# Two-layer trunk: pooling and gated convolution, then multi-head attention

A Trainium2 kernel in raw Bass, and a series of changes to it. Each change is traced through the code, then its result is given.

The sync engine streams 49 weight units through the four slots of `raw`. Units outside `NATIVE` are split by the scalar engine into `w_hi` and by the vector engine into `w_lo`, each with three slots, and the tensor engine multiplies the parts into PSUM banks. Layer 0 builds a pooled branch `ya` and a convolution branch `yb` that is centred and normalised; layer 1 is attention with a softmax. Every engine runs its own program, and counting semaphores such as `hi_cut`, `lo_cut`, `unit_done`, `sq_ready` and `rms_sum` order them. `YP`, the pooled output, shares its bytes with `SQ`, the buffer of squares, which is written both before the pooling and after it.

## The inputs

The reference program's inputs, by name, type and shape:

~~~text
x: float32 [1, 256, 1024]
norm0_g: float32 [1, 1024]
w_in0: float32 [1, 1024, 5120]
pool_w: float32 [1, 4, 256, 256]
pool_scale: float32 [1, 1024]
conv_w: float32 [1, 31, 1024]
conv_b: float32 [1, 1024]
cnorm_g: float32 [1, 1024]
cnorm_b: float32 [1, 1024]
w_out0: float32 [1, 2048, 1024]
norm1_g: float32 [1, 1024]
w_in1: float32 [1, 1024, 4096]
q_norm_g: float32 [1, 64]
k_norm_g: float32 [1, 64]
w_out1: float32 [1, 1024, 1024]
~~~

## The kernel

This version passes the check below. Parts that the changes do not touch are left out, as marked.

~~~python
from contextlib import ExitStack
import concourse.bass as bass
from concourse import mybir
F32 = mybir.dt.float32
F32R = mybir.dt.float32r
ALU = mybir.AluOpType
ACT = mybir.ActivationFunctionType
AX_X = mybir.AxisListType.X
P = 128
S = 256
D = 1024
KD = D // P
TT = S // P
HEADS, DH = 16, 64
TAPS = 31
PAD = TAPS - 1
EPS = 1e-6
UNIT = 2048
UC = UNIT // KD
WINDOWS = (2, 4, 8, 16)
APAD = 16
FAR = 1.0e30
BG = [2 * i for i in range(4)]
BV = [2 * i + 1 for i in range(4)]
A = [8 + g for g in range(4)]
ZB = [12 + i for i in range(4)]
PW = 16
ZA = [17 + i for i in range(4)]
OA = [21 + i for i in range(4)]
OB = [25 + i for i in range(4)]
Z1 = [29 + i for i in range(4)]
KU = [33 + 3 * j for j in range(4)]
QU = [34 + 3 * j for j in range(4)]
VU = [35 + 3 * j for j in range(4)]
O1 = [45 + i for i in range(4)]
NU = 49
NATIVE = frozenset((0, 3, 5, 7, 9, 11, 13, 15, 17, 19))
WARM = 20
RAW = 4
CUT = 3
G0, PS, CB, CG, CBETA, G1 = (8 * i for i in range(6))
GQ, GK = 48, 49
CW = 50
NV = CW + KD * TAPS
IC = 0
DIST = IC + 4 * 15
IDN = DIST + 384
QSC = IDN + P
NC = QSC + KD
def cut_index(n):
    return sum(1 for m in range(n) if m not in NATIVE)
CUTS = [n for n in range(NU) if n not in NATIVE]
STEPS = 24
CUT_HI_AT, CUT_LO_AT = 2, 5
SUM_AT, NORM_AT = 0, 4
KT_AT, QT_AT = 15, STEPS + 1
def head_steps(j):
    gap, to_turn, to_values, first = (6, 7, 10, 4) if j < 3 else (4, 6, 9, 3)
    scores = [gap * i + first for i in range(4)]
    return scores, [s + to_turn for s in scores], [s + to_values for s in scores]
def taps_in_slot(n):
    return 18 if n in (A[1] + 1, A[3] + 1) else 11
CONV_GROUPS = ((0, 1), (2, 3), (4, 5, 6))
CONV_PE = 7
CONV_CUT = 16
CONV_ORDER = [(c, k) for group in CONV_GROUPS for k in range(1, TAPS) for c in group]
EARLY = (BG[0], BV[0]), (Z1[0], Z1[1])
def hybrid_trunk(nc, xT, w, vec, const, out):
    with ExitStack() as ctx:
        def sb(name, shape, dt=F32):
            return ctx.enter_context(nc.sbuf_tensor(name, shape, dt))
        def sem(name):
            return ctx.enter_context(nc.semaphore(name))
        raw = sb("raw", [P, RAW, UNIT])
        w_hi = sb("w_hi", [P, CUT, UNIT], F32R)
        w_lo = sb("w_lo", [P, CUT, UNIT], F32R)
        X = sb("X", [P, KD, S])
        H = sb("H", [P, KD, S])
        h_hi = sb("h_hi", [P, KD, S], F32R)
        h_lo = sb("h_lo", [P, KD, S], F32R)
        ya_hi = sb("ya_hi", [P, KD, S], F32R)
        ya_lo = sb("ya_lo", [P, KD, S], F32R)
        yb_hi = sb("yb_hi", [P, KD, S], F32R)
        yb_lo = sb("yb_lo", [P, KD, S], F32R)
        root = sb("root", [P, S])
        rinv = sb("rinv", [P, S])
        V_ = sb("params", [P, NV])
        C_ = sb("consts", [P, NC])
        ones = sb("ones", [P, P])
        eps = sb("eps", [P, 1])
        primed = sb("primed", [P, 8])
        mhalf = sb("mhalf", [P, 8])
        qscale = sb("qscale", [P, KD])
        ident = C_[:, IDN:IDN + P]
        dist = C_[:, DIST:DIST + 384]
        scratch = sb("scratch", [P, 12800])
        at = 0
        def part(n):
            nonlocal at
            v = scratch[:, at:at + n]
            at += n
            return v
        U = part(KD * (PAD + S)).rearrange("p (c t) -> p c t", c=KD)
        V = part(KD * S).rearrange("p (c t) -> p c t", c=KD)
        SZ = part(2 * KD * S).rearrange("p (c t) -> p c t", c=2 * KD)
        YP = part(KD * S).rearrange("p (c t) -> p c t", c=KD)
        SG = part(2 * S)
        AP = part(2 * (APAD + S)).rearrange("p (c t) -> p c t", c=2)
        W1 = part(2 * (APAD + S)).rearrange("p (c t) -> p c t", c=2)
        W2 = part(2 * (APAD + S)).rearrange("p (c t) -> p c t", c=2)
        FX = part(2 * 15).rearrange("p (c t) -> p c t", c=2)
        assert at <= 12800
        SQ = YP
        diag = SZ[:, 0:KD, :].rearrange("p c t -> p (c t)").rearrange("p (k m) -> p k m", m=P)
        at = 0
        SZ1 = part(KD * S).rearrange("p (c t) -> p c t", c=KD)
        qT = part(4 * S).rearrange("p (b c t) -> p b c t", b=2, c=2)
        kT = part(4 * S).rearrange("p (b c t) -> p b c t", b=2, c=2)
# ... lines 119 to 132 left out
        bank = [ctx.enter_context(nc.psum_tensor(f"bank{i}", [P, 512], F32)) for i in range(8)]
        TR, SC, PV = bank[4], (bank[5], bank[6]), bank[7]
# ... lines 135 to 149 left out
        sz_ready, yp_ready = sem("sz_ready"), sem("yp_ready")
        ya_ready, yahi_ready, yalo_ready = sem("ya_ready"), sem("yahi_ready"), sem("yalo_ready")
        first_tap, tap = sem("first_tap"), sem("tap")
        mean_sum, centred, normed, swished = sem("mean_sum"), sem("centred"), sem("normed"), sem("swished")
        yb_ready, ybhi_ready, yblo_ready = sem("yb_ready"), sem("ybhi_ready"), sem("yblo_ready")
        bank_closed, x_updated = sem("bank_closed"), sem("x_updated")
# ... lines 156 to 164 left out
        def column(c, n=1):
            return V_[:, c:c + n]
        def halves(t, slot, half):
            return t[:, slot, half * (UNIT // 2):(half + 1) * (UNIT // 2)]
        @block.sync
        def _(sp):
            for i in range(2):
                sp.dma_start(X[:, 4 * i:4 * i + 4, :], xT[:, 4 * i:4 * i + 4, :]).then_inc(x_in[i], 16)
            for n in range(NU):
                m = n - RAW
                if m >= 0:
                    if m in NATIVE:
                        sp.wait_ge(unit_done, m + 1)
                    else:
                        sp.wait_ge(lo_cut, 2 * cut_index(m) + 2)
                sp.dma_start(raw[:, n % RAW, :], w[n, :, :]).then_inc(raw_in[n % RAW], 16)
# ... lines 181 to 187 left out
        def _(pool):
            nc.gpsimd.memset(ones[:, :], 1.0 / D).then_inc(ones_set, 1)
            nc.gpsimd.memset(eps[:, :], EPS).then_inc(ones_set, 1)
            nc.gpsimd.memset(mhalf[:, :], -0.5).then_inc(pads_set, 1)
            nc.gpsimd.memset(U[:, :, 0:PAD], 0.0).then_inc(pads_set, 1)
# ... lines 193 to 195 left out
            pool.wait_ge(pads_set, 3)
            nc.gpsimd.tensor_tensor(qscale[:, :], C_[:, QSC:QSC + KD], column(GQ).to_broadcast([P, KD]),
                                    ALU.mult).then_inc(qs_set, 1)
            for a, b in ((0, CONV_CUT), (CONV_CUT, TAPS)):
                pool.wait_ge(qs_set, 1)
                if a:
                    pool.wait_ge(conv_done, 1)
                w0 = CW + TAPS * CONV_PE
                nc.gpsimd.tensor_tensor(diag[:, 0:b - a, :], ident.unsqueeze(1).to_broadcast([P, b - a, P]),
                                        V_[:, w0 + a:w0 + b].unsqueeze(2).to_broadcast([P, b - a, P]),
                                        ALU.mult).then_inc(diag_ready, 1)
            for r in range(8):
                pool.wait_ge(qk_ss, r + 1)
                nc.gpsimd.tensor_scalar(sr[:, r % 2, :], ss[:, r % 2, :], EPS, None, ALU.add).then_inc(qk_sr, 1)
                pool.wait_ge(qk_sr, r + 1)
                nc.gpsimd.tensor_tensor(si[:, r % 2, :], sr[:, r % 2, :], mhalf[:, :], ALU.pow).then_inc(qk_si, 1)
        @block.scalar
        def _(act):
            def cut_hi(n):
                if n >= NU or n in NATIVE:
                    return
                s = cut_index(n)
                act.wait_ge(raw_in[n % RAW], 16 * (n // RAW + 1))
                if s >= CUT:
                    act.wait_ge(unit_done, CUTS[s - CUT] + 1)
                for half in range(2):
                    nc.scalar.copy(halves(w_hi, s % CUT, half), halves(raw, n % RAW, half)).then_inc(hi_cut, 1)
            def square(group, m, source):
                nc.scalar.activation(SQ[:, 2 * m:2 * m + 2, :], source[:, 2 * m:2 * m + 2, :], ACT.Square).then_inc(sq_ready, 1)
            def take_root(source, n):
                act.wait_ge(rms_sum, n)
                nc.scalar.activation(root[:, :], source[:, 0:S], ACT.Sqrt, bias=eps[:, 0:1]).then_inc(root_ready, 1)
            primings = 0
            def prime(func):
                nonlocal primings
                nc.scalar.activation(primed[:, primings:primings + 1], eps[:, :], func)
                primings += 1
            def high_h(step, m):
                act.wait_ge(h_ready, 4 * step + m + 1)
                to = h_hi if step % 2 else ya_hi
                nc.scalar.copy(to[:, 2 * m:2 * m + 2, :], H[:, 2 * m:2 * m + 2, :]).then_inc(hhi_ready, 1)
            def late_gate(layer, i, dst, func, done):
                act.wait_ge(late, 2 * layer + i + 1)
                nc.scalar.activation(dst, dst, func).then_inc(done, 1)
            act.dma_start(V_[:, :], vec).then_inc(vec_in, 16)
            act.wait_ge(ones_set, 2)
            prime(ACT.Sqrt)
            for m in range(4):
                if m % 2 == 0:
                    act.wait_ge(x_in[m // 2], 16)
                square(0, m, X)
            for m in range(4):
                high_h(0, m)
            cut_hi(1)
            take_root(bank[4], 1)
            prime(ACT.Sigmoid)
            cut_hi(2)
            for m in range(4):
                high_h(1, m)
            late_gate(0, 0, SG[:, :], ACT.Sigmoid, sig_ready)
            for n in range(1, OA[0] + 1):
                cut_hi(n + 2)
                if n - 1 in ZA:
                    i = n - 1 - ZA[0]
                    act.wait_ge(ya_ready, i + 1)
                    nc.scalar.copy(ya_hi[:, 2 * i:2 * i + 2, :], SZ[:, 2 * i:2 * i + 2, :]).then_inc(yahi_ready, 1)
                if n in ZB:
# ... lines 263 to 265 left out
                if n in BG:
                    i = n // 2
                    act.wait_ge(unit_done, n + 1)
                    if i >= 1:
                        act.wait_ge(u_ready, i)
                    nc.scalar.activation(SG[:, :], bank[n % 4][:, :], ACT.Sigmoid).then_inc(sig_ready, 1)
                if n in BG[1:] or n == A[0]:
                    for c in (n - 2, n - 1):
# ... lines 274 to 276 left out
                            nc.scalar.activation(V[:, c, :], U[:, c, 0:S], ACT.Identity, bias=column(CB + c),
                                                 scale=column(CW + TAPS * c)).then_inc(first_tap, 1)
                if n in A:
                    g = n - A[0]
                    act.wait_ge(unit_done, n + 1)
                    if g == 0:
                        act.wait_ge(pads_set, 3)
                    else:
                        act.wait_ge(pooled, g)
                    nc.scalar.copy(AP[:, :, APAD:APAD + S],
                                   bank[n % 4][:, :].rearrange("p (c t) -> p c t", c=2)).then_inc(a_ready, 1)
                if n in ZB or n in ZA:
                    i = n - ZB[0] if n in ZB else n - ZA[0]
                    c = (KD if n in ZB else 0) + 2 * i
                    act.wait_ge(unit_done, n + 1)
                    nc.scalar.activation(SZ[:, c:c + 2, :], bank[n % 4][:, :].rearrange("p (c t) -> p c t", c=2),
                                         ACT.Silu).then_inc(sz_ready, 1)
                if n == ZB[0]:
                    act.wait_ge(conv_done, 2)
                    nc.scalar.activation(V[:, CONV_PE, :], bank[5][:, 0:S], ACT.Identity,
                                         bias=column(CB + CONV_PE)).then_inc(conv_out, 1)
                if n == PW:
                    act.wait_ge(unit_done, n + 1)
                    act.wait_ge(plo_ready, 4)
                    for e in range(KD):
                        nc.scalar.mul(YP[:, e, :], bank[4 + e // 2][:, S * (e % 2):S * (e % 2) + S],
                                      column(PS + e)).then_inc(yp_ready, 1)
            act.wait_ge(ya_ready, 4)
            for m in range(4):
                act.wait_ge(centred, m + 1)
                square(1, m, V)
            cut_hi(OA[0] + 3)
            prime(ACT.Sqrt)
            cut_hi(OB[0])
            take_root(bank[2], 2)
            prime(ACT.Silu)
            for m in range(5):
                for c in (2 * m, 2 * m + 1) if m < 4 else ():
                    act.wait_ge(normed, m + 1)
                    nc.scalar.activation(V[:, c, :], V[:, c, :], ACT.Silu, bias=column(CBETA + c),
                                         scale=column(CG + c)).then_inc(swished, 1)
                if m >= 1:
                    act.wait_ge(yb_ready, m)
                    nc.scalar.copy(yb_hi[:, 2 * m - 2:2 * m, :], SZ[:, KD + 2 * m - 2:KD + 2 * m, :]).then_inc(ybhi_ready, 1)
            for n in range(OB[1], Z1[1]):
                cut_hi(n)
            prime(ACT.Sqrt)
            for m in range(4):
                act.wait_ge(x_updated, m + 1)
                square(2, m, X)
                high_h(2, m)
            cut_hi(Z1[1])
            take_root(bank[0], 3)
            cut_hi(Z1[2])
            for m in range(4):
                high_h(3, m)
            cut_hi(Z1[3])
            def head_exp(h):
                for t, (a, b) in enumerate(((0, 128), (128, 384))):
                    act.wait_ge(neg_ready, 2 * h + t + 1)
                    if h >= 2 and t == 0:
                        act.wait_ge(p_turned, h - 1)
                    nc.scalar.activation(prob[:, h % 2, a:b], neg[:, h % 2, a:b], ACT.Exp, scale=-1.0,
                                         bias=nmax[:, h % 2, t:t + 1],
                                         accum_out=den[:, h % 2, t:t + 1]).then_inc(exped, 1)
            def head_turn_out(h):
                act.wait_ge(p_turned, h + 1)
                if h >= 2:
                    act.wait_ge(pv_done, h - 1)
                nc.scalar.copy(pT[:, h % 2, :], TR[:, 0:384]).then_inc(p_out, 1)
            def heads_hi(pair):
                act.wait_ge(oz_ready, pair + 1)
                nc.scalar.copy(ya_hi[:, pair, :], oz[:, pair % 2, :]).then_inc(ozhi_ready, 1)
# ... lines 350 to 362 left out
            for i, n in enumerate(Z1):
                if i > 1:
                    cut_hi(n + 2)
                to = SZ1[:, 2 * i:2 * i + 2, :]
                if n in EARLY[1]:
                    late_gate(1, i, to, ACT.Silu, sz1_ready)
                else:
                    act.wait_ge(unit_done, n + 1)
                    nc.scalar.activation(to, bank[n % 4][:, :].rearrange("p (c t) -> p c t", c=2),
                                         ACT.Silu).then_inc(sz1_ready, 1)
            def qk_squares(n, j, isq):
                r = 2 * j + isq
                act.wait_ge(unit_done, n + 1)
                if r >= 1:
                    act.wait_ge(qk_ss, r)
                nc.scalar.activation(sq1[:, :], bank[n % 4][:, :], ACT.Square, scale=DH ** -0.5).then_inc(qk_sq, 1)
            def qk_turn_out(j, isq):
                r = 2 * j + isq
                act.wait_ge(qk_turned, r + 1)
                if isq:
                    act.wait_ge(qs_set, 1)
                for c in range(2):
                    nc.scalar.mul((qT if isq else kT)[:, j % 2, c, :], TR[:, c * S:c * S + S],
                                  qscale[:, 2 * j + c:2 * j + c + 1] if isq else column(GK)).then_inc(qk_out, 1)
            for j in range(4):
                for u, n in enumerate((KU[j], QU[j], VU[j])):
                    for step in range(8):
# ... lines 390 to 393 left out
                        if step == CUT_HI_AT:
                            cut_hi(n + 2)
                        if s == KT_AT:
                            qk_turn_out(j, 0)
                    if u < 2:
                        qk_squares(n, j, u)
                    else:
                        act.wait_ge(unit_done, n + 1)
                        if j >= 2:
                            act.wait_ge(pv_done, 4 * (j - 1))
                        nc.scalar.copy(vv[:, j % 2, :, :], bank[n % 4][:, :].rearrange("p (t c) -> p t c", t=2)
                                       ).then_inc(v_out, 1)
            for s in range(STEPS + 12):
# ... lines 407 to 414 left out
        def _(dve):
            def cut_lo(n):
                if n >= NU or n in NATIVE:
                    return
                s = cut_index(n)
                for half in range(2):
                    dve.wait_ge(hi_cut, 2 * s + half + 1)
                    nc.vector.tensor_tensor(halves(w_lo, s % CUT, half), halves(raw, n % RAW, half),
                                            halves(w_hi, s % CUT, half).bitcast(F32), ALU.subtract).then_inc(lo_cut, 1)
            def gained(layer, m):
                for c in (2 * m, 2 * m + 1):
                    last = nc.vector.tensor_scalar(H[:, c, :], X[:, c, :], column((G0, G1)[layer] + c), None, ALU.mult)
                last.then_inc(h_ready, 1)
            def low_h(step, m):
                dve.wait_ge(hhi_ready, 4 * step + m + 1)
                hi, lo = (h_hi, h_lo) if step % 2 else (ya_hi, ya_lo)
                nc.vector.tensor_tensor(lo[:, 2 * m:2 * m + 2, :], H[:, 2 * m:2 * m + 2, :],
                                        hi[:, 2 * m:2 * m + 2, :].bitcast(F32), ALU.subtract).then_inc(hlo_ready, 1)
            folds = 0
            def fold(group, pairs):
                nonlocal folds
                steps = ((0, 4, 4), (0, 2, 2), (0, 1, 1)) if pairs == 4 else ((0, 2, 2), (0, 4, 2))
                for i, (a, b, n) in enumerate(steps):
                    if pairs == 4 and i == 0:
                        dve.wait_ge(sq_ready, 4 * group + 4)
                    elif pairs == 3:
                        dve.wait_ge(sq_ready, 4 * group + i + 2)
                    if i:
                        dve.wait_ge(folded, folds)
                    nc.vector.tensor_tensor(SQ[:, a:a + n, :], SQ[:, a:a + n, :], SQ[:, b:b + n, :],
                                            ALU.add).then_inc(folded, 1)
                    folds += 1
            def take_inverse(n):
                dve.wait_ge(root_ready, n)
                nc.vector.reciprocal(rinv[:, :], root[:, :]).then_inc(rinv_ready, 1)
                dve.wait_ge(rinv_ready, n)
            def over_rms(layer):
                if layer == 0:
                    dve.wait_ge(unit_done, BG[0] + 1)
                for m in range(5):
                    if m < 4:
                        nc.vector.tensor_tensor(H[:, 2 * m:2 * m + 2, :], H[:, 2 * m:2 * m + 2, :],
                                                rinv[:, :].unsqueeze(1).to_broadcast([P, 2, S]),
                                                ALU.mult).then_inc(h_ready, 1)
                    if m:
                        low_h(2 * layer + 1, m - 1)
            def scale_late(layer, i, dst):
                n = EARLY[layer][i]
                dve.wait_ge(unit_done, n + 1)
                nc.vector.tensor_tensor(dst, bank[n % 4][:, :].rearrange("p (c t) -> p c t", c=2),
                                        rinv[:, :].unsqueeze(1).to_broadcast([P, 2, S]), ALU.mult).then_inc(late, 1)
            SG2 = SG[:, :].rearrange("p (c t) -> p c t", c=2)
            dve.wait_ge(vec_in, 16)
# ... lines 468 to 472 left out
            for m in range(4):
                low_h(0, m)
            cut_lo(1)
            take_inverse(1)
            cut_lo(2)
            over_rms(0)
            scale_late(0, 0, SG2)
            def window_sums(g):
# ... lines 481 to 484 left out
                for lv in range(g + 1):
                    shift = 1 << lv
                    lo = APAD if lv == g else 2 * shift
                    dst = (W1, W2)[lv % 2]
                    if lv:
                        dve.wait_ge(win, count + lv)
                    nc.vector.tensor_tensor(dst[:, :, lo:APAD + S], src[:, :, lo:APAD + S],
                                            src[:, :, lo - shift:APAD + S - shift], ALU.add).then_inc(win, 1)
                    src = dst
                dve.wait_ge(win, count + g + 1)
                F = width - 1
                inv = C_[:, IC + 15 * g:IC + 15 * g + F].unsqueeze(1).to_broadcast([P, 2, F])
                nc.vector.scalar_tensor_tensor(YP[:, 2 * g:2 * g + 2, F:S], src[:, :, APAD + F:APAD + S], 1.0 / width,
                                               AP[:, :, APAD + F:APAD + S], ALU.mult, ALU.subtract)
                if g == 0:
                    dve.wait_ge(const_in, 16)
                nc.vector.tensor_tensor(FX[:, :, 0:F], src[:, :, APAD:APAD + F], inv, ALU.mult).then_inc(win, 1)
                dve.wait_ge(win, count + g + 2)
                nc.vector.tensor_tensor(YP[:, 2 * g:2 * g + 2, 0:F], FX[:, :, 0:F], AP[:, :, APAD:APAD + F],
                                        ALU.subtract).then_inc(pooled, 1)
            done = 0
            def taps(count, ready):
                nonlocal done
                for _ in range(count):
                    if done == len(CONV_ORDER):
                        return
                    c, k = CONV_ORDER[done]
                    group = next(g for g in CONV_GROUPS if c in g)
                    if max(group) // 2 >= ready:
                        return
                    src = U[:, c, k:k + S]
                    wk = column(CW + TAPS * c + k)
                    if k == 1:
                        dve.wait_ge(first_tap, c + 1)
                    else:
                        dve.wait_ge(tap, done - len(group) + 1)
                    nc.vector.scalar_tensor_tensor(V[:, c, :], src, wk, V[:, c, :], ALU.mult, ALU.add).then_inc(tap, 1)
                    done += 1
            assert BG[0] in NATIVE
            dve.wait_ge(pads_set, 3)
            def centre():
                dve.wait_ge(mean_sum, 1)
                for m in range(4):
                    nc.vector.tensor_tensor(V[:, 2 * m:2 * m + 2, :], V[:, 2 * m:2 * m + 2, :],
                                            bank[1][:, 0:S].unsqueeze(1).to_broadcast([P, 2, S]),
                                            ALU.subtract).then_inc(centred, 1)
            for n in range(1, OA[0] + 1):
                if n < OA[0]:
                    cut_lo(n + 2)
                m = n - 1
                if m in BV:
                    i = m // 2
                    dve.wait_ge(sig_ready, i + 1)
                    dve.wait_ge(unit_done, m + 1)
                    value = bank[m % 4][:, :].rearrange("p (c t) -> p c t", c=2)
                    if m in EARLY[0]:
                        scale_late(0, 1, W1[:, :, 0:S])
                        dve.wait_ge(late, 2)
                        value = W1[:, :, 0:S]
                    nc.vector.tensor_tensor(U[:, 2 * i:2 * i + 2, PAD:PAD + S], value, SG2, ALU.mult).then_inc(u_ready, 1)
                if m in A:
                    window_sums(m - A[0])
                if n in ZB:
                    g = n - ZB[0]
                    dve.wait_ge(phi_ready, g + 1)
                    nc.vector.tensor_tensor(yb_lo[:, 2 * g:2 * g + 2, :], YP[:, 2 * g:2 * g + 2, :],
                                            yb_hi[:, 2 * g:2 * g + 2, :].bitcast(F32), ALU.subtract).then_inc(plo_ready, 1)
                if m in ZA:
                    i = m - ZA[0]
                    dve.wait_ge(sz_ready, 4 + i + 1)
                    dve.wait_ge(yp_ready, 2 * i + 2)
                    nc.vector.tensor_tensor(SZ[:, 2 * i:2 * i + 2, :], SZ[:, 2 * i:2 * i + 2, :],
                                            YP[:, 2 * i:2 * i + 2, :], ALU.mult).then_inc(ya_ready, 1)
                taps(len(CONV_ORDER) if n == OA[0] else taps_in_slot(n), (m + 1) // 2)
                if n == OA[0]:
                    centre()
                    cut_lo(n + 2)
                if m in ZA:
                    dve.wait_ge(yahi_ready, i + 1)
                    nc.vector.tensor_tensor(ya_lo[:, 2 * i:2 * i + 2, :], SZ[:, 2 * i:2 * i + 2, :],
                                            ya_hi[:, 2 * i:2 * i + 2, :].bitcast(F32), ALU.subtract).then_inc(yalo_ready, 1)
            fold(1, 4)
            cut_lo(OA[0] + 3)
            cut_lo(OB[0])
            take_inverse(2)
            dve.wait_ge(sq_ready, 8)
            for m in range(4):
                nc.vector.tensor_tensor(V[:, 2 * m:2 * m + 2, :], V[:, 2 * m:2 * m + 2, :],
                                        rinv[:, :].unsqueeze(1).to_broadcast([P, 2, S]), ALU.mult).then_inc(normed, 1)
            dve.wait_ge(sz_ready, 8)
            for m in range(5):
                if m < 4:
                    dve.wait_ge(swished, 2 * m + 2)
                    nc.vector.tensor_tensor(SZ[:, KD + 2 * m:KD + 2 * m + 2, :], SZ[:, KD + 2 * m:KD + 2 * m + 2, :],
                                            V[:, 2 * m:2 * m + 2, :], ALU.mult).then_inc(yb_ready, 1)
                if m >= 1:
                    dve.wait_ge(ybhi_ready, m)
                    nc.vector.tensor_tensor(yb_lo[:, 2 * m - 2:2 * m, :], SZ[:, KD + 2 * m - 2:KD + 2 * m, :],
                                            yb_hi[:, 2 * m - 2:2 * m, :].bitcast(F32), ALU.subtract).then_inc(yblo_ready, 1)
            for n in range(OB[1], Z1[1]):
                cut_lo(n)
            def residual(m, layer):
                if m < 3:
                    dve.wait_ge(bank_closed, 3 * layer + m + 1)
                else:
                    dve.wait_ge(unit_done, (Z1[0], NU)[layer])
                nc.vector.tensor_tensor(X[:, 2 * m:2 * m + 2, :], X[:, 2 * m:2 * m + 2, :],
                                        bank[(4, 0)[layer] + m][:, :].rearrange("p (c t) -> p c t", c=2),
                                        ALU.add).then_inc(x_updated, 1)
            for m in range(5):
# ... lines 595 to 600 left out
                if m == 2:
                    fold(2, 3)
            cut_lo(Z1[1])
            take_inverse(3)
            cut_lo(Z1[2])
            over_rms(1)
            cut_lo(Z1[3])
            def head_bias(h):
                slope = 2.0 ** (-8.0 * (h + 1) / HEADS)
                dve.wait_ge(scored, h + 1)
                if h >= 2:
                    dve.wait_ge(exped, 2 * h - 2)
                for t, (a, b) in enumerate(((0, 128), (128, 384))):
                    nc.vector.tensor_tensor_reduce(neg[:, h % 2, a:b], dist[:, a:b], SC[h % 2][:, a:b], slope, 3.0e38,
                                                   ALU.add, ALU.min,
                                                   nmax[:, h % 2, t:t + 1]).then_inc(neg_ready, 1)
            def head_scale(h):
                dve.wait_ge(exped, 2 * h + 2)
                nc.vector.reciprocal(rden[:, h % 2, :], den[:, h % 2, :]).then_inc(rden_ready, 1)
                dve.wait_ge(rden_ready, h + 1)
                for t, (a, b) in enumerate(((0, 128), (128, 384))):
                    nc.vector.tensor_scalar(prob[:, h % 2, a:b], prob[:, h % 2, a:b], rden[:, h % 2, t:t + 1], None,
                                            ALU.mult).then_inc(prob_ready, 1)
            def heads_gate(pair):
                dve.wait_ge(pv_done, 2 * pair + 2)
                if pair >= 2:
                    dve.wait_ge(ozlo_ready, pair - 1)
                    dve.wait_ge(ozhi_ready, pair - 1)
                if pair == 0:
                    dve.wait_ge(sz1_ready, 4)
                nc.vector.tensor_tensor(oz[:, pair % 2, :], PV[:, 0:S], SZ1[:, pair, :], ALU.mult).then_inc(oz_ready, 1)
            def heads_lo(pair):
                dve.wait_ge(ozhi_ready, pair + 1)
                nc.vector.tensor_tensor(ya_lo[:, pair, :], oz[:, pair % 2, :], ya_hi[:, pair, :].bitcast(F32),
                                        ALU.subtract).then_inc(ozlo_ready, 1)
            def attention_step(j, s):
                for quad, at in ((j - 1, s + STEPS), (j, s)):
# ... lines 638 to 650 left out
            for i, n in enumerate(Z1):
                if i > 1:
                    cut_lo(n + 2)
                if n in EARLY[1]:
                    scale_late(1, i, SZ1[:, 2 * i:2 * i + 2, :])
            def qk_sums(j, isq):
                r = 2 * j + isq
                dve.wait_ge(qk_sq, r + 1)
                nc.vector.tensor_reduce(ss[:, isq, :], sq1[:, :].rearrange("p (h d) -> p h d", d=DH),
                                        AX_X, ALU.add).then_inc(qk_ss, 1)
            def qk_norm(n, j, isq):
                r = 2 * j + isq
                src = bank[n % 4][:, :].rearrange("p (h d) -> p h d", d=DH)
                dve.wait_ge(qk_si, r + 1)
                if r >= 2:
                    dve.wait_ge(qk_turned, r - 1)
                nc.vector.tensor_tensor(qn[:, isq, :, :].rearrange("p t (h d) -> p (t h) d", d=DH), src,
                                        si[:, isq, :].unsqueeze(2).to_broadcast([P, 8, DH]),
                                        ALU.mult).then_inc(qk_normed, 1)
# ... lines 670 to 688 left out
        def _(pe):
            def product(dst, stationary, moving, start, stop):
                (wh, wl), (ah, al) = stationary, moving
                nc.tensor.matmul(dst, wh, ah, start=start, stop=False, skip_group_check=True)
                nc.tensor.matmul(dst, wh, al, start=False, stop=False, skip_group_check=True)
                return nc.tensor.matmul(dst, wl, ah, start=False, stop=stop, skip_group_check=True)
            def arrived(n, half):
                if n in NATIVE:
                    if half == 0:
                        pe.wait_ge(raw_in[n % RAW], 16 * (n // RAW + 1))
                else:
                    pe.wait_ge(lo_cut, 2 * cut_index(n) + half + 1)
            def piece(n, a, b):
                s = cut_index(n) % CUT
                return raw[:, n % RAW, a:b], (w_hi[:, s, a:b], w_lo[:, s, a:b])
            def channel_step(n, k, h_wait=None):
                if k % 4 == 0:
                    arrived(n, k // 4)
                if h_wait == 0 and n in NATIVE:
                    if k % 2 == 0:
                        pe.wait_ge(h_ready, k // 2 + 1)
# ... lines 710 to 723 left out
            def token_step(n, k):
                if k % 4 == 0:
                    arrived(n, k // 4)
                _, (wh, wl) = piece(n, k * UC, (k + 1) * UC)
                for t in range(TT):
                    ah, al = h_hi[:, k, t * P:t * P + P], h_lo[:, k, t * P:t * P + P]
                    last = product(bank[n % 4][:, t * UC:t * UC + UC], (ah, al), (wh, wl),
                                   k == 0 and t == 0, k == KD - 1)
                if k == KD - 1:
                    last.then_inc(unit_done, 1)
            def out_product(n, kt, m, y, tile, acc, start, stop):
                a = kt * D + m * P
                wr, wp = piece(n, a, a + P)
                y_hi, y_lo = y
                return product(bank[acc + m // 2][:, S * (m % 2):S * (m % 2) + S], wp,
                               (y_hi[:, tile, :], y_lo[:, tile, :]), start and m % 2 == 0, stop)
# ... lines 740 to 742 left out
            def square_sums(folds, tiles, dst, last_group=None):
                if folds:
                    pe.wait_ge(folded, folds)
                else:
                    pe.wait_ge(sq_ready, 12)
                for c in tiles:
                    last = nc.tensor.matmul(dst[:, 0:S], ones[:, :], SQ[:, c, :], start=(c == 0), stop=(c == tiles[-1]),
                                            skip_group_check=True)
                if last_group is not None:
                    last.then_inc(rms_sum, 1)
            def conv_taps(a, b):
                if a == 0:
                    pe.wait_ge(u_ready, CONV_PE // 2 + 1)
                pe.wait_ge(diag_ready, 1 if a == 0 else 2)
                for k in range(a, b):
                    last = nc.tensor.matmul(bank[5][:, 0:S], diag[:, k - a, :], U[:, CONV_PE, k:k + S],
                                            start=(k == 0), stop=(k == TAPS - 1), skip_group_check=True)
                last.then_inc(conv_done, 1)
# ... lines 761 to 797 left out
            def channel_mean(tiles):
                for c in tiles:
                    if c == CONV_PE:
                        pe.wait_ge(conv_out, 1)
                    else:
                        group = next(g for g in CONV_GROUPS if c in g)
                        pe.wait_ge(tap, CONV_ORDER.index((group[-1], TAPS - 1)) + 1)
                    last = nc.tensor.matmul(bank[1][:, 0:S], ones[:, :], V[:, c, :], start=(c == CONV_PE), stop=(c == 6),
                                            skip_group_check=True)
                if tiles[-1] == 6:
                    last.then_inc(mean_sum, 1)
            pe.wait_ge(yp_ready, KD)
            for i, n in enumerate(OA):
# ... lines 811 to 852 left out
            def turn_qk(j, isq):
                pe.wait_ge(qk_normed, 2 * j + isq + 1)
                turn_bank_free()
                for c in range(2):
                    for t in range(TT):
                        last = nc.tensor.transpose(TR[:, c * S + t * P:c * S + t * P + P],
                                                   qn[:, isq, t, c * P:c * P + P], ident)
                last.then_inc(qk_turned, 1)
                turned.append(("qk", 4 * j + 2 * isq + 2))
            turned = []
            def turn_bank_free():
                if turned:
                    kind, count = turned[-1]
                    pe.wait_ge(qk_out if kind == "qk" else p_out, count)
            def head_scores(h):
                j, c, r = h // 4, (h // 2) % 2, DH * (h % 2)
                pe.wait_ge(qk_out, 4 * j + 4)
                if h >= 2:
                    pe.wait_ge(neg_ready, 2 * h - 2)
                nc.tensor.matmul(SC[h % 2][:, 0:P], qT[r:r + DH, j % 2, c, 0:P], kT[r:r + DH, j % 2, c, 0:P],
                                 start=True, stop=True, skip_group_check=True)
                nc.tensor.matmul(SC[h % 2][:, P:P + S], qT[r:r + DH, j % 2, c, P:S], kT[r:r + DH, j % 2, c, :],
                                 start=False, stop=True, skip_group_check=True).then_inc(scored, 1)
            def head_turn(h):
                pe.wait_ge(prob_ready, 2 * h + 2)
                turn_bank_free()
                for i, (a, b) in enumerate(((0, 0), (128, 128), (256, 256))):
                    last = nc.tensor.transpose(TR[:, a:a + P], prob[:, h % 2, b:b + P], ident)
                last.then_inc(p_turned, 1)
                turned.append(("p", h + 1))
            def head_values(h):
                j, r = h // 4, DH * (h % 2)
                pe.wait_ge(p_out, h + 1)
                pe.wait_ge(v_out, j + 1)
                if h % 2 == 0 and h >= 2:
                    pe.wait_ge(oz_ready, h // 2)
                a = DH * (h % 4)
                nc.tensor.matmul(PV[r:r + DH, 0:S], vv[:, j % 2, 0, a:a + DH], pT[:, h % 2, 0:S],
                                 start=True, stop=False, skip_group_check=True)
                nc.tensor.matmul(PV[r:r + DH, P:S], vv[:, j % 2, 1, a:a + DH], pT[:, h % 2, S:S + P],
                                 start=False, stop=True, skip_group_check=True).then_inc(pv_done, 1)
            def attention_step(j, s):
                for quad, at in ((j - 1, s + STEPS), (j, s)):
                    if not 0 <= quad < 4:
                        continue
                    scores, turns, values = head_steps(quad)
                    for i in range(4):
                        if at == scores[i]:
                            head_scores(4 * quad + i)
                        if at == turns[i]:
                            head_turn(4 * quad + i)
                        if at == values[i]:
                            head_values(4 * quad + i)
# ... lines 906 to 949 left out
            for m in range(KD):
                last = out_product(O1[3], 1, m, (ya_hi, ya_lo), 7, 0, False, True)
                if m % 2 == 1:
                    last.then_inc(bank_closed if m < KD - 1 else unit_done, 1)
def kernel(x, norm0_g, w_in0, pool_w, pool_scale, conv_w, conv_b, cnorm_g, cnorm_b, w_out0,
           norm1_g, w_in1, q_norm_g, k_norm_g, w_out1):
# ... lines 956 to 958 left out
    def tiles(v):
        return np.asarray(v).reshape(KD, P).T
    def columns(wt, c):
        return np.asarray(wt)[0][:, c:c + UC].reshape(KD, P, UC).transpose(1, 0, 2).reshape(P, UNIT)
    def rows(wt, i):
        return np.asarray(wt)[0][2 * P * i:2 * P * (i + 1)].reshape(2, P, D).transpose(1, 0, 2).reshape(P, UNIT)
# ... lines 965 to 994 left out
    args = [nc.dram_tensor(n, a.shape, F32, kind="ExternalInput").ap() for n, a in arrays.items()]
    out = nc.dram_tensor("out", (P, KD, S), F32, kind="ExternalOutput").ap()
# ... lines 997 to 1000 left out
~~~

## The check

Each version is built for the chip and then run in the instruction-level simulator with its race detector on. The run must end, and the outputs must be finite and agree with the reference within bounds. A version can fail by a data race (a PSUM bank conflict among them), a semaphore race, a deadlock, NaN or inf, wrong values, a read of memory that it has not written, or a refusal by the build. The simulator fills memory that was never written with NaN and refuses most reads of bytes that still belong to an earlier tile.

## Change 1, to the kernel above

~~~diff
--- before.py
+++ after.py
@@ -88,7 +88,7 @@
         C_ = sb("consts", [P, NC])
         ones = sb("ones", [P, P])
         eps = sb("eps", [P, 1])
-        primed = sb("primed", [P, 8])
+        primed = sb("primed", [P, 1])
         mhalf = sb("mhalf", [P, 8])
         qscale = sb("qscale", [P, KD])
         ident = C_[:, IDN:IDN + P]
@@ -225,11 +225,8 @@
             def take_root(source, n):
                 act.wait_ge(rms_sum, n)
                 nc.scalar.activation(root[:, :], source[:, 0:S], ACT.Sqrt, bias=eps[:, 0:1]).then_inc(root_ready, 1)
-            primings = 0
             def prime(func):
-                nonlocal primings
-                nc.scalar.activation(primed[:, primings:primings + 1], eps[:, :], func)
-                primings += 1
+                nc.scalar.activation(primed[:, :], eps[:, :], func)
             def high_h(step, m):
                 act.wait_ge(h_ready, 4 * step + m + 1)
                 to = h_hi if step % 2 else ya_hi
@@ -301,12 +298,13 @@
                     for e in range(KD):
                         nc.scalar.mul(YP[:, e, :], bank[4 + e // 2][:, S * (e % 2):S * (e % 2) + S],
                                       column(PS + e)).then_inc(yp_ready, 1)
-            act.wait_ge(ya_ready, 4)
-            for m in range(4):
-                act.wait_ge(centred, m + 1)
-                square(1, m, V)
             cut_hi(OA[0] + 3)
             prime(ACT.Sqrt)
+            for m in range(4):
+                act.wait_ge(centred, m + 1)
+                if m == 0:
+                    act.wait_ge(ya_ready, 4)
+                square(1, m, V)
             cut_hi(OB[0])
             take_root(bank[2], 2)
             prime(ACT.Silu)
@@ -522,15 +520,8 @@
                     done += 1
             assert BG[0] in NATIVE
             dve.wait_ge(pads_set, 3)
-            def centre():
-                dve.wait_ge(mean_sum, 1)
-                for m in range(4):
-                    nc.vector.tensor_tensor(V[:, 2 * m:2 * m + 2, :], V[:, 2 * m:2 * m + 2, :],
-                                            bank[1][:, 0:S].unsqueeze(1).to_broadcast([P, 2, S]),
-                                            ALU.subtract).then_inc(centred, 1)
             for n in range(1, OA[0] + 1):
-                if n < OA[0]:
-                    cut_lo(n + 2)
+                cut_lo(n + 2)
                 m = n - 1
                 if m in BV:
                     i = m // 2
@@ -555,16 +546,19 @@
                     dve.wait_ge(yp_ready, 2 * i + 2)
                     nc.vector.tensor_tensor(SZ[:, 2 * i:2 * i + 2, :], SZ[:, 2 * i:2 * i + 2, :],
                                             YP[:, 2 * i:2 * i + 2, :], ALU.mult).then_inc(ya_ready, 1)
-                taps(len(CONV_ORDER) if n == OA[0] else taps_in_slot(n), (m + 1) // 2)
-                if n == OA[0]:
-                    centre()
-                    cut_lo(n + 2)
+                taps(taps_in_slot(n), (m + 1) // 2)
                 if m in ZA:
                     dve.wait_ge(yahi_ready, i + 1)
                     nc.vector.tensor_tensor(ya_lo[:, 2 * i:2 * i + 2, :], SZ[:, 2 * i:2 * i + 2, :],
                                             ya_hi[:, 2 * i:2 * i + 2, :].bitcast(F32), ALU.subtract).then_inc(yalo_ready, 1)
+            taps(len(CONV_ORDER), 4)
+            dve.wait_ge(mean_sum, 1)
+            for m in range(4):
+                nc.vector.tensor_tensor(V[:, 2 * m:2 * m + 2, :], V[:, 2 * m:2 * m + 2, :],
+                                        bank[1][:, 0:S].unsqueeze(1).to_broadcast([P, 2, S]),
+                                        ALU.subtract).then_inc(centred, 1)
+            cut_lo(OA[0] + 3)
             fold(1, 4)
-            cut_lo(OA[0] + 3)
             cut_lo(OB[0])
             take_inverse(2)
             dve.wait_ge(sq_ready, 8)
~~~

The change makes `primed` one column, puts a cut and the `ACT.Sqrt` priming before the squares, and moves the last taps and centring after the vector loop. Two things are to be checked: whether successive `prime` writes to the same bytes of `primed` are ordered, and whether `cut_hi(OA[0] + 3)` and `cut_lo(OA[0] + 3)` complete without needing work queued behind them.

Every `prime` now writes the same column, so a wait must cover the earlier write. The first precedes the group 0 squares, and `take_root(bank[4], 1)` awaits their `rms_sum` before `prime(ACT.Sigmoid)`. That one precedes `sig_ready` 1, which returns as `u_ready` 1 at unit 2. `prime(ACT.Sqrt)` precedes the squares; `sq_ready` 8 passes through `fold(1, 4)` and `square_sums` to `rms_sum` 2, awaited before `prime(ACT.Silu)`. That one precedes `swished`, which returns as `yb_ready`. The Trainium skill's page "PSUM — Partial Sum Buffer" calls ScalarE's queue strict FIFO, so each returned signal covers the priming ahead of it.

Unit 24 has cut index 14, and `CUTS[11]` is 21, so `cut_hi(OA[0] + 3)` awaits `unit_done` 22 and `raw_in[0]` 112. That load awaits `lo_cut` 22; unit 21's weights need 24, raised at n = 19. The `ya` pairs are written inside both loops. The squares lead through `rinv` to `yb`, downstream of these inputs. `cut_lo(OA[0] + 3)` then takes `hi_cut` 29 and 30, raised ahead of the squares, after centring has issued all four `centred`.

Verdict: it passes the check.

Result: the version passed the check.

## Change 2, on top of change 1

~~~diff
--- before.py
+++ after.py
@@ -298,13 +298,12 @@
                     for e in range(KD):
                         nc.scalar.mul(YP[:, e, :], bank[4 + e // 2][:, S * (e % 2):S * (e % 2) + S],
                                       column(PS + e)).then_inc(yp_ready, 1)
+            act.wait_ge(ya_ready, 4)
+            for m in range(4):
+                act.wait_ge(centred, m + 1)
+                square(1, m, V)
             cut_hi(OA[0] + 3)
             prime(ACT.Sqrt)
-            for m in range(4):
-                act.wait_ge(centred, m + 1)
-                if m == 0:
-                    act.wait_ge(ya_ready, 4)
-                square(1, m, V)
             cut_hi(OB[0])
             take_root(bank[2], 2)
             prime(ACT.Silu)
~~~

The change moves the four `square(1, m, V)` calls, with their `ya_ready` and `centred` waits, ahead of `cut_hi(OA[0] + 3)` and `prime(ACT.Sqrt)`. Two things are to be checked: whether the vector engine raises `centred` to 4 before it waits on `hi_cut` in `cut_lo(OA[0] + 3)`, and whether every read of `YP` finishes before the squares overwrite it as `SQ`.

The vector engine issues its four `centred` subtractions, then `cut_lo(OA[0] + 3)`, which awaits `hi_cut` 29 and 30. The squares therefore get `centred` 4 before that wait, and `cut_hi(OA[0] + 3)` follows them. `ya_ready` 4 means all four products with `YP` are complete, and the earlier `yb_lo` reads raised `plo_ready` 4, awaited at `PW`. `SQ` is free.

A third place decides. `primed` is one column, and `prime` raises no semaphore. The scalar engine now issues the squares, `cut_hi(OA[0] + 3)`, `prime(ACT.Sqrt)`, `cut_hi(OB[0])`, `take_root(bank[2], 2)` and `prime(ACT.Silu)`. Between the primings it awaits `raw_in[1]` 112, `unit_done` 23 and `rms_sum` 2. `rms_sum` returns through `folded`; `fold(1, 4)` awaits `sq_ready` 8 and follows `hi_cut` 30, both signalled before the Sqrt priming. The later `hi_cut` 31 and 32 go to `cut_lo(OB[0])`, issued after the fold. The two writes of `primed` race. Per the PSUM page of the Trainium skill ScalarE's queue is strict FIFO and the values are throwaway, so a chip would not be harmed.

Verdict: it fails with a data race.

Result: the version failed with a data race.

~~~text
RaceCondition: Single-core race (core 0)
WRITE(primed) without proper synchronization with prior op WRITE(primed) which is Activation instruction #91, but this WRITE is only synchronized with Activation instructions through #90.
Prior Instruction I-380 : ACT Activation out=[dt.float32@primed_set:[[1, 128], [1, 1]]] in=[dt.float32@eps_set:[[1, 128], [1, 1]], 0, 1, 0] func=ActivationFunctionType.Sqrt 
Current Instruction I-387 : ACT Activation out=[dt.float32@primed_set:[[1, 128], [1, 1]]] in=[dt.float32@eps_set:[[1, 128], [1, 1]], 0, 1, 0] func=ActivationFunctionType.Silu 
~~~

## Change 3, to the kernel above

~~~diff
--- before.py
+++ after.py
@@ -301,11 +301,12 @@
                     for e in range(KD):
                         nc.scalar.mul(YP[:, e, :], bank[4 + e // 2][:, S * (e % 2):S * (e % 2) + S],
                                       column(PS + e)).then_inc(yp_ready, 1)
-            act.wait_ge(ya_ready, 4)
+            cut_hi(OA[0] + 3)
             for m in range(4):
                 act.wait_ge(centred, m + 1)
+                if m == 0:
+                    act.wait_ge(ya_ready, 4)
                 square(1, m, V)
-            cut_hi(OA[0] + 3)
             prime(ACT.Sqrt)
             cut_hi(OB[0])
             take_root(bank[2], 2)
~~~

The change moves `cut_hi(OA[0] + 3)` ahead of the four `square(1, m, V)` calls and places the `ya_ready` wait after the first `centred` wait. Two things are to be checked: whether the `unit_done` count awaited in `cut_hi(OA[0] + 3)` is reachable before any of those squares runs, and whether the `ya_ready` wait still precedes every write of `SQ` over `YP`.

Unit 24 has cut index 14, slot 14 % 3 = 2, last filled by index 11, and `CUTS[11]` is 21. `cut_hi(OA[0] + 3)` thus awaits `unit_done` 22, the end of unit 21, plus `raw_in[0]` 112, whose load awaits `lo_cut` 22. Unit 21's weights need `lo_cut` 24, raised by `cut_lo(21)` at n = 19, and `yp_ready` 8 dates from `PW`. The `ya` pairs come from both loops; the last `ya_lo` follows `centre()` and `cut_lo(23)`, which need `mean_sum` and `hi_cut` 28, again ahead of the squares. The squares go the other way, through `fold(1, 4)`, `rinv` and `V` into `yb`. The wait is met without them.

`square(1, 0, V)` is the first write of `SQ` over the pooled `YP`, and at m = 0 the `ya_ready` 4 wait stands directly before it on the scalar engine. The vector engine raises that count after its four products have read `YP`, and each product awaited `yp_ready`, so the scalar engine's own writes of `YP` are covered as well. Its `yb_lo` reads were closed by `plo_ready` 4 at `PW`. The other three squares follow in program order, behind the same wait.

Verdict: it passes the check.

Result: the version passed the check.

## Change 4, on top of change 1

~~~diff
--- before.py
+++ after.py
@@ -34,7 +34,7 @@
 VU = [35 + 3 * j for j in range(4)]
 O1 = [45 + i for i in range(4)]
 NU = 49
-NATIVE = frozenset((0, 3, 5, 7, 9, 11, 13, 15, 17, 19))
+NATIVE = frozenset((0, 5, 7, 9, 11, 13, 15, 17, 19))
 WARM = 20
 RAW = 4
 CUT = 3
@@ -299,12 +299,12 @@
                         nc.scalar.mul(YP[:, e, :], bank[4 + e // 2][:, S * (e % 2):S * (e % 2) + S],
                                       column(PS + e)).then_inc(yp_ready, 1)
             cut_hi(OA[0] + 3)
-            prime(ACT.Sqrt)
             for m in range(4):
                 act.wait_ge(centred, m + 1)
                 if m == 0:
                     act.wait_ge(ya_ready, 4)
                 square(1, m, V)
+            prime(ACT.Sqrt)
             cut_hi(OB[0])
             take_root(bank[2], 2)
             prime(ACT.Silu)
~~~

The change takes unit 3 out of `NATIVE`, so its weights are split into `w_hi` and `w_lo`, and moves `prime(ACT.Sqrt)` after the squares. Two things are to be checked: whether the renumbered `cut_index` and `CUTS` keep each cut slot's reuse behind its last reader without a cycle of waits, and whether `hi_cut` and `lo_cut` counts agree across all engines.

`CUTS` now begins 1, 2, 3, 4, 6, so unit 3 takes index 2 and later cuts move up by one. Index s reuses slot s % 3 once `unit_done` reaches `CUTS[s - CUT] + 1`: unit 4 awaits 2, unit 6 awaits 3, unit 8 awaits 4. Each names a unit whose cuts stand earlier on both engines, so no circle forms. `hi_cut` and `lo_cut` rise by two per cut and the printed waits all use `cut_index`; the load of unit 7 awaits `lo_cut` 6 for unit 3. The counts agree.

The fault is at `primed`, one column that `prime` writes without a semaphore. The scalar engine issues the squares, `prime(ACT.Sqrt)`, `cut_hi(OB[0])`, `take_root(bank[2], 2)`, `prime(ACT.Silu)`. Between the primings it awaits `raw_in[1]` 112, `unit_done` 23 and `rms_sum` 2. `rms_sum` returns through `folded` from `sq_ready` 8, the fourth square, which precedes the Sqrt priming. `hi_cut` 33 and 34 go to `cut_lo(OB[0])`, issued after `fold(1, 4)`. The two writes of `primed` race for the detector; both values are throwaway, so a chip would not be harmed.

Verdict: it fails with a data race.

Result: the version failed with a data race.

~~~text
RaceCondition: Single-core race (core 0)
WRITE(primed) without proper synchronization with prior op WRITE(primed) which is Activation instruction #93, but this WRITE is only synchronized with Activation instructions through #92.
Prior Instruction I-384 : ACT Activation out=[dt.float32@primed_set:[[1, 128], [1, 1]]] in=[dt.float32@eps_set:[[1, 128], [1, 1]], 0, 1, 0] func=ActivationFunctionType.Sqrt 
Current Instruction I-391 : ACT Activation out=[dt.float32@primed_set:[[1, 128], [1, 1]]] in=[dt.float32@eps_set:[[1, 128], [1, 1]], 0, 1, 0] func=ActivationFunctionType.Silu 
~~~
